# A change to a kernel

A Trainium2 kernel in raw Bass. Each change is traced through the code before it is run; then its result is given, and at the end why.

## The inputs

From the reference program:

~~~python
D_MODEL = 1024
BATCH = 1
SEQ = 512
DEPTH = 1
DEC_BATCH = 1
DEC_SEQ = 32
PAST_LEN = 128
CHUNK = 64
QBLOCK = 128
H_D = 4
DK_D = 64
DV_D = 128
H_R = 4
DK_R = 128
DV_R = 128
MIX_WIDTH = H_D * DV_D + H_R * DV_R
IN_COLS = 2 * H_D * 2 * DK_D + H_D * DV_D + 2 * H_R * DK_R + 2 * H_R * DV_R
N_MEM = 256
H_X = 4
HD_X = D_MODEL // H_X
PEER_HEADS = 8
N_KEYS = 128
N_EXPERTS = N_KEYS * N_KEYS
PEER_TOPK = 16
D_KEY = 256
PEER_BLOCK = 256
EPS = 1e-6
kernel_name = 'hybrid_diffattn_retnet_peer_stream_step'
_drawn_inputs = setup_inputs
def setup_inputs(seed: int = 0) -> dict:
    key = jax.random.key(seed)
    ks = jax.random.split(key, 32)
    nrm = lambda k, shape, s: jax.random.normal(k, shape, jnp.float32) * s
    gain = lambda k, shape: 1.0 + 0.01 * jax.random.normal(k, shape, jnp.float32)
    return {
        'x_prompt': nrm(ks[0], (BATCH, SEQ, D_MODEL), 1.0),
        'x_sample': nrm(ks[1], (DEC_BATCH, DEC_SEQ, D_MODEL), 1.0),
        'mem_prompt': nrm(ks[2], (BATCH, N_MEM, D_MODEL), 1.0),
        'cache_da_k': nrm(ks[3], (DEPTH, DEC_BATCH, PAST_LEN, H_D, 2, DK_D), 1.0),
        'cache_da_v': nrm(ks[4], (DEPTH, DEC_BATCH, PAST_LEN, H_D, DV_D), 1.0),
        'state_ret': nrm(ks[5], (DEPTH, DEC_BATCH, H_R, DK_R, DV_R), 1.0),
        'cache_mem_k': nrm(ks[6], (DEPTH, DEC_BATCH, N_MEM, H_X, HD_X), 1.0),
        'cache_mem_v': nrm(ks[7], (DEPTH, DEC_BATCH, N_MEM, H_X, HD_X), 1.0),
        'g_mix': gain(ks[8], (DEPTH, D_MODEL)),
        'w_in': nrm(ks[9], (DEPTH, D_MODEL, IN_COLS), D_MODEL ** -0.5),
        'lam_q1': nrm(ks[10], (DEPTH, DK_D), 0.1),
        'lam_k1': nrm(ks[11], (DEPTH, DK_D), 0.1),
        'lam_q2': nrm(ks[12], (DEPTH, DK_D), 0.1),
        'lam_k2': nrm(ks[13], (DEPTH, DK_D), 0.1),
        'g_da': gain(ks[14], (DEPTH, H_D, DV_D)),
        'g_ret': gain(ks[15], (DEPTH, H_R, DV_R)),
        'w_out': nrm(ks[16], (DEPTH, MIX_WIDTH, D_MODEL), MIX_WIDTH ** -0.5),
        'g_cross': gain(ks[17], (DEPTH, D_MODEL)),
        'g_mem': gain(ks[18], (DEPTH, D_MODEL)),
        'w_xq': nrm(ks[19], (DEPTH, D_MODEL, D_MODEL), D_MODEL ** -0.5),
        'w_xk': nrm(ks[20], (DEPTH, D_MODEL, D_MODEL), D_MODEL ** -0.5),
        'w_xv': nrm(ks[21], (DEPTH, D_MODEL, D_MODEL), D_MODEL ** -0.5),
        'w_xo': nrm(ks[22], (DEPTH, D_MODEL, D_MODEL), D_MODEL ** -0.5),
        'g_ffn': gain(ks[23], (DEPTH, D_MODEL)),
        'w_pq': nrm(ks[24], (DEPTH, D_MODEL, PEER_HEADS * D_KEY), D_MODEL ** -0.5),
        'peer_k1': nrm(ks[25], (DEPTH, PEER_HEADS, N_KEYS, D_KEY // 2), (D_KEY // 2) ** -0.5),
        'peer_k2': nrm(ks[26], (DEPTH, PEER_HEADS, N_KEYS, D_KEY // 2), (D_KEY // 2) ** -0.5),
        'peer_u': nrm(ks[27], (DEPTH, N_EXPERTS, D_MODEL), D_MODEL ** -0.5),
        'peer_v': nrm(ks[28], (DEPTH, N_EXPERTS, D_MODEL), PEER_HEADS ** -0.5),
        'g_final': gain(ks[29], (D_MODEL,)),
    }
def setup_inputs(seed=0):
    import zlib
    import numpy as np
    out = dict(_drawn_inputs(seed))
    spreads = {}
    factors = {'g_mix': 2.877,
     'lam_q1': 5.719,
     'g_da': 19.953,
     'g_ret': 5.601,
     'g_cross': 8.0,
     'g_mem': 5.785,
     'g_ffn': 29.264,
     'g_final': 34.167,
     'cache_da_k': 7.273,
     'cache_da_v': 8.0}
    for name, (base, spread) in spreads.items():
        noise = np.random.default_rng([zlib.crc32(name.encode()), seed]).standard_normal(out[name].shape)
        drawn = base * np.exp(spread * noise) if base else spread * noise
        out[name] = __import__('jax').numpy.asarray(drawn.astype(out[name].dtype))
    for name, factor in factors.items():
        out[name] = (out[name] * factor).astype(out[name].dtype)
    return out
~~~

## The kernel

This version passes the check below. Parts that the changes do not touch are left out, as marked.

~~~python
from contextlib import ExitStack
import numpy as np
import concourse.bass as bass
from concourse import mybir
ALU = mybir.AluOpType
ACT = mybir.ActivationFunctionType
AX_X = mybir.AxisListType.X
F32 = mybir.dt.float32
F32R = mybir.dt.float32r
BF16 = mybir.dt.bfloat16
U32 = mybir.dt.uint32
P = 128
D = 1024
C = D // P
TP, TS = 512, 32
T = TP + TS
HT = T // 2
TILES = [(0, 128), (128, 128), (256, 128), (384, 128), (512, 32)]
NT = len(TILES)
HEADS = 4
DK = 64
PAST = 128
CHUNK = 64
MEM = 256
# ... lines 25 to 35 left out
MK, MV, XQ = 0, 2, 4
NB_X = 6
SLOTS = 7
# ... lines 39 to 44 left out
N_WO = 7 * HEADS
N_XQ = N_WO + C
N_XO = N_XQ + 2 * HEADS
FRONT = N_XO + C
S_QR, S_MK0, S_KR, S_MK1, S_VR, S_GR, S_MV0 = range(7)
S_MV1, S_QD, S_KD, S_VD = range(4)
RAW_SLOT = {QD: S_QD, KD: S_KD, VD: S_VD, QR: S_QR, KR: S_KR, VR: S_VR, GR: S_GR}
XO_SLOT = [4, 5, 2, 3, 0, 1, 2, 3]
XO_TURN = [HEADS + 5, HEADS + 5] + [2 * HEADS + 3] * 4 + [2 * HEADS + 4] * 2
PQ_TURN = [2 * HEADS + 4, 2 * HEADS + 4, 2 * HEADS + 5, 2 * HEADS + 5]
GROUP = 4
CTOK = 32
NG = TS
# ... lines 58 to 79 left out
STEPS = P // KG
# ... lines 81 to 85 left out
class Plan:
    def __init__(self, nc, start):
        self.nc, self.end, self.start_of = nc, start, {}
    def place(self, name, shape, dt=F32):
        at = -(-self.end // 32) * 32
        self.start_of[name] = at
        self.end = at + (2 if dt == BF16 else 4) * int(np.prod(shape[1:]))
        return self.nc.alloc_sbuf_tensor_at(name, shape, dt, offset=at)
# ... lines 94 to 103 left out
def encoder_step(nc, d):
    with ExitStack() as whole:
# ... lines 106 to 122 left out
        wring = plan.place("wring", [P, SLOTS, C, P])
        bank = [whole.enter_context(nc.psum_tensor(f"bank{b}", [P, 512], F32)) for b in range(8)]
        x_landed = [sem(f"x_landed{p}") for p in range(4)]
        const_landed = sem("const_landed")
        w_landed = [sem(f"w_landed{s}") for s in range(SLOTS)]
# ... lines 128 to 130 left out
        vec, passed = sem("vec_steps"), sem("waits_passed")
        lam_ready = sem("lam_ready")
        out_stored = sem("out_stored")
        in_done, in_taken = sem("in_done"), sem("in_taken")
# ... lines 135 to 139 left out
        dsq_ready, dss_ready, drms_ready, mixed_ready = (
            sem("dsq_ready"), sem("dss_ready"), sem("drms_ready"), sem("mixed_ready"))
# ... lines 142 to 146 left out
        wo_done, wo_taken = sem("wo_done"), sem("wo_taken")
        xo_done, xo_taken = sem("xo_done"), sem("xo_taken")
# ... lines 149 to 153 left out
        xs_ready, xmax_ready, xe_ready, xp_ready, xt_ready, xt_taken, xpv_ready, xpv_taken = (
            sem("xs_ready"), sem("xmax_ready"), sem("xe_ready"), sem("xp_ready"), sem("xt_ready"),
            sem("xt_taken"), sem("xpv_ready"), sem("xpv_taken"))
        mk_stored, mv_stored = sem("mk_stored"), sem("mv_stored")
        unit_done, unit_taken = sem("unit_done"), sem("unit_taken")
        hi_ready, lo_ready = sem("hi_ready"), sem("lo_ready")
# ... lines 160 to 170 left out
        mixed_high, mixed_low, last_low = sem("mixed_high"), sem("mixed_low"), sem("last_low")
# ... lines 172 to 185 left out
        hs = [halves.place(n, [P, C, T], F32R) for n in ("h_hi", "h_lo")]
        us01 = [halves.place(n, [P, 2, C, P], F32R) for n in ("u_hi", "u_lo")]
        front = Plan(nc, halves.end)
# ... lines 189 to 196 left out
        memn = fr("memn", [P, C, MEM])
        hp = fr("hp", [P, NPAR])
        qdT, kdT, qrT, krT, grT = (fr(n, [P, T]) for n in ("qdT", "kdT", "qrT", "krT", "grT"))
        vd, vr, kn = (fr(n, [P, NT, P]) for n in ("vd", "vr", "kn"))
        ck, cv, st_in = fr("ck", [P, PAST]), fr("cv", [P, P]), fr("st_in", [P, P])
        S = fr("S", [P, 2, 2, TP])
# ... lines 203 to 211 left out
        mkT, mv = fr("mkT", [P, 2, MEM]), fr("mv", [P, 2, MEM])
        cmk, cmv = fr("cmk", [P, 2, MEM]), fr("cmv", [P, 2, MEM])
        xqT = fr("xqT", [P, 2, T])
        E = fr("E", [P, 2, MEM])
        eT = fr("eT", [P, MEM])
        xm, xn, xr = (fr(n, [P, 2]) for n in ("xm", "xn", "xr"))
        vT = xqT[:, 0]
# ... lines 219 to 224 stand in the diff
        assert front.end <= ZEROS_AT
        zeros = Plan(nc, ZEROS_AT).place("zeros", [P, ZW])
        first = Plan(nc, halves.end)
        us23 = [first.place(n, [P, 2, C, P], F32R) for n in ("u_hi_2", "u_lo_2")]
        us = [[us01[k][:, q] for q in range(2)] + [us23[k][:, q] for q in range(2)] for k in range(2)]
        late_at = first.end
        spare = Plan(nc, plan.start_of["wring"] + 4 * 4 * C * P)
# ... lines 232 to 263 left out
        ret.end = max(ret.end, late_at + 56 * 1024)
# ... lines 265 to 307 left out
        def half(h):
            return slice(h * HT, (h + 1) * HT)
# ... lines 310 to 315 left out
        NORM_MIX, NORM_MEM, NORM_CROSS, NORM_FFN, NORM_FINAL = range(5)
        H_FINAL = 2 * C
# ... lines 318 to 323 stand in the diff
        def room(i, u):
# ... lines 325 to 330 stand in the diff
            eng.wait_ge(st_stored, 32 + 32 * HEADS)
            eng.wait_ge(mk_stored, 16 + 16 * HEADS)
            eng.wait_ge(mv_stored, 16 + 16 * HEADS)
        @block.sync
        def _(sp):
            for s in (*act_stored, kd_stored, mk_stored, mv_stored):
# ... lines 337 to 344 left out
            def weights(slot, src):
                sp.dma_start(wring[:, slot], src).then_inc(w_landed[slot], 16)
# ... lines 347 to 355 left out
            def head_cache(h):
                sp.dma_start(ck[:], d["cache_k"][h]).then_inc(cache_landed, 16)
                sp.dma_start(cv[:], d["cache_v"][h]).then_inc(cache_landed, 16)
# ... lines 359 to 363 left out
            def store_differential(h, keys, values):
# ... lines 365 to 367 left out
                sp.dma_start(d["vd_out"][h], vd[:, 0:4]).then_inc(vd_stored, 16)
                sp.dma_start(d["vds_out"][h], vd[0:TS, 4]).then_inc(vd_stored, 16)
            def store_memory_keys(i):
                after(in_taken, in_sbuf(i, U_MK1))
                sp.dma_start(d["mk_out"][i], mkT[:]).then_inc(mk_stored, 16)
# ... lines 373 to 452 left out
            def memory_keys(h):
                sp.dma_start(mkT[:], d["mk_out"][h]).then_inc(mk_landed, 16)
            def cached_keys(h):
                sp.dma_start(cmk[:], d["cache_mem_k"][h]).then_inc(cmk_landed, 16)
            def memory_values(h):
                sp.dma_start(mv[:], d["mv_out"][h]).then_inc(mv_landed, 16)
# ... lines 459 to 600 left out
        def _(pool):
            def low(n, slot, dst, hi):
                pool.wait_ge(hi_ready, n + 1)
                pool.tensor_tensor(dst, wring[:, slot], hi.bitcast(F32), ALU.subtract).then_inc(lo_ready, 1)
            def low_block(n, raw, slot):
                low(n, raw, us[1][slot], us[0][slot])
# ... lines 607 to 611 left out
            def low_mixed(first, chunks, to):
                for k, c in enumerate(chunks):
                    pool.wait_ge(mixed_high, first + k + 1)
                    pool.tensor_tensor(to[1][:, c], mixedT[:, c], to[0][:, c].bitcast(F32),
                                       ALU.subtract).then_inc(mixed_low, 1)
# ... lines 617 to 623 left out
            with pool.Fori(0, HEADS - 1) as i:
                of_head(i, VR)
                of_head(i, GR)
                for b in (QD, KD, VD, KR, QR):
# ... lines 628 to 637 stand in the diff
                                       hs[0][:, c, half(0)].bitcast(F32), ALU.subtract).then_inc(first_low, 1)
            low_block(N_XQ, XQ, 0)
            low_block(N_XQ + 1, XQ + 1, 1)
            with pool.Fori(0, HEADS) as i:
                for b in range(2):
# ... lines 643 to 649 stand in the diff
                for j in range(4):
                    low_block(i * 4 + (FRONT + 4 + j), j, j % 2)
# ... lines 652 to 697 left out
            for k in range(KG):
                to, src = slice(NG * k, NG * k + NG), slice(STEPS * k, STEPS * k + STEPS)
                pool.dma_start(eidx[to, P:NROWS], eu[0:NG, src]).then_inc(shuf_landed, 16)
                pool.dma_start(gk[to, P:NROWS], gk_of[0:NG, src]).then_inc(shuf_landed, 16)
                pool.dma_start(aidx[to, P:NROWS], au[0:NG, src]).then_inc(shuf_landed, 16)
# ... lines 703 to 725 left out
        def _(pe):
# ... lines 727 to 740 left out
            def passes(out, whi, wlo, xhi, xlo, first, last):
                pe.matmul(out, whi, xhi, start=first, stop=False)
                pe.matmul(out, whi, xlo, start=False, stop=False)
                return pe.matmul(out, wlo, xhi, start=False, stop=last)
# ... lines 745 to 749 left out
            def halves_ready(n):
                pe.wait_ge(hi_ready, n + 1)
                pe.wait_ge(lo_ready, n + 1)
            def product(out, slot, c, h, first, last, of=hs):
                return passes(out, us[0][slot][:, c], us[1][slot][:, c], of[0][:, c, half(h)],
                              of[1][:, c, half(h)], first, last)
            def as_normed(outs, slot, k, before, done):
                for c in range(C):
                    chunk_normed(k, before, c)
                    for h in range(2):
                        m = product(outs[h][:, 0:HT], slot, c, h, c == 0, c == C - 1)
                        if c == C - 1:
                            m.then_inc(done, 1)
            def as_split(outs, slot, before, done, of, free=False):
                for c in range(C):
                    pe.wait_ge(xl_ready, before + c + 1)
                    for h in range(2):
                        m = product(outs[h][:, 0:HT], slot, c, h, c == 0, c == C - 1, of)
                        if c == C - 1:
                            m.then_inc(done, 1)
                    if free and c < C - 1:
                        m.then_inc(chunk_free, 1)
            def project(i, b, free, first=0):
                halves_ready(block_number(i, b))
                for h in range(2):
                    pe.wait_ge(in_taken, free + h)
                    for c in range(C):
                        m = product(bank[(first + h) % 2][:, 0:HT], HALF_SLOT[b], c, h, c == 0, c == C - 1)
                    m.then_inc(in_done, 1)
            def turn_values(taken, free):
                pe.wait_ge(in_taken, taken)
                pe.wait_ge(in_taken, free)
                for t in range(NT):
                    rows = TILES[t][1]
# ... lines 784 to 794 stand in the diff
                pe.wait_ge(in_taken, room(i, U_MV + b))
                for mt in range(2):
                    for c in range(C):
                        m = pe.matmul(bank[b][:, mt * P:(mt + 1) * P], memn[:, c, mt * P:(mt + 1) * P],
                                      wring[:, slot, c], start=c == 0, stop=c == C - 1)
                m.then_inc(in_done, 1)
# ... lines 801 to 817 left out
            def turn(i, t):
# ... lines 819 to 831 left out
            def values(i, t):
                rows = TILES[t][1]
                pe.wait_ge(at_taken, i * NT + t + 2)
                pe.wait_ge(pv_taken, i * NT + t + 1)
                o = bank[5 + t % 2][:, 0:rows]
                if t < 4:
                    for k in range(t + 1):
                        m = pe.matmul(o, vd[:, k], aT[:, k * P:(k + 1) * P], start=k == 0, stop=k == t)
                else:
                    pe.matmul(o, cv[:], aT[:, 0:rows], start=True, stop=False)
                    m = pe.matmul(o, vd[0:TS, 4], aT[0:TS, P:P + rows], start=False, stop=True)
                m.then_inc(pv_ready, 1)
            def sums(src, ready_sem, value, done):
                pe.wait_ge(ready_sem, value)
                pe.matmul(bank[6][:, 0:HT], ones[:], src[:, 0:HT], start=True, stop=True)
                pe.matmul(bank[7][:, 0:HT], ones[:], src[:, HT:T], start=True, stop=True).then_inc(done, 1)
            def mixer_turn(i, last):
# ... lines 849 to 875 stand in the diff
                    rows = TILES[t][1]
                    out = bank[0][:, t * P:(t + 1) * P] if t < 4 else bank[1][0:rows, 0:P]
# ... lines 878 to 886 left out
                pe.wait_ge(in_taken, in_sbuf(i, U_KT + 1))
                pe.wait_ge(drms_ready, i * 2 + 1)
# ... lines 889 to 892 left out
                m.then_inc(u_ready, 1)
                if not last:
# ... lines 895 to 901 stand in the diff
                for t in range(NT):
                    q0, rows = TILES[t]
# ... lines 904 to 907 left out
                        m = pe.matmul(out, before, qs[:, q0:q0 + rows], start=False, stop=True)
                m.then_inc(ro_ready, 1)
# ... lines 910 to 922 stand in the diff
                    turn_values(in_sbuf(i, U_VD + 1), room(i, U_VDT + 1))
            halves_ready(block_number(0, QD))
            pe.wait_ge(in_taken, 2)
            as_normed(bank[0:2], HALF_SLOT[QD], NORM_MIX, 0, in_done)
            project(0, KD, 3)
            norm_sums(NORM_MEM, MEM)
# ... lines 929 to 952 stand in the diff
                            pe.wait_ge(last_low, 1)
                        elif h == 0:
                            pe.wait_ge(first_low, 1)
# ... lines 956 to 962 stand in the diff
            def crossed_output():
                for h in range(2):
                    for b in range(2):
# ... lines 966 to 972 stand in the diff
                mixer_turn(i, False)
            mixer_turn(HEADS - 1, True)
            mixed_output()
            halves_ready(N_XQ)
            as_split(bank[2:4], 0, 0, x_done, h2)
            norm_sums(NORM_CROSS, T)
            def query_unit(turn, k):
                b, h = k // 2, k % 2
                halves_ready(N_XQ + (turn * 2 + b))
                pe.wait_ge(x_taken, turn * 4 + (k + 1))
# ... lines 983 to 985 left out
            def cross_head(i, last):
                def xscores(t):
                    rows = TILES[t][1]
                    if t >= 2:
                        pe.wait_ge(xe_ready, i * NT + t)
# ... lines 991 to 1009 left out
                def xvalues(t):
# ... lines 1011 to 1019 left out
                    for b in range(2):
                        o = bank[5 + t % 2][:, b * P:b * P + rows]
                        for k in range(2):
# ... lines 1023 to 1034 stand in the diff
                xscores(1)
                next_queries(0)
                for t in range(NT):
# ... lines 1038 to 1052 stand in the diff
            with pe.Fori(0, HEADS - 1) as i:
                cross_head(i, False)
            cross_head(HEADS - 1, True)
            crossed_output()
            def unit(n, j, h, slot):
                pe.wait_ge(unit_taken, n * 2 + (h + 1))
                out = bank[(2 * j + h + 2) % 4][:, 0:HT]
                for c in range(C):
                    m = product(out, slot, c, h, c == 0, c == C - 1)
                m.then_inc(unit_done, 1)
# ... lines 1063 to 1094 left out
            def first_products(g, j, pooled):
                pe.wait_ge(hi_ready, g * GROUP + (FRONT + NPQ + j + 1))
# ... lines 1097 to 1171 left out
        def _(act):
# ... lines 1173 to 1187 left out
            def split_high(slot, landed, dst_slot):
                act.wait_ge(w_landed[slot], landed)
                act.activation(us[0][dst_slot], wring[:, slot], ACT.Copy).then_inc(hi_ready, 1)
            LOADS = {QD: (32, 16), KD: (32, 16), VD: (32, 16), QR: (32, 16), KR: (32, 32),
                     VR: (16, 16), GR: (16, 16)}
            def high_of_head(i, b):
                per_head, first = LOADS[b]
                split_high(RAW_SLOT[b], i * per_head + first, HALF_SLOT[b])
            def high_halves(k):
                for c in range(C):
                    act.wait_ge(hc_ready, C * k + c + 1)
# ... lines 1199 to 1209 stand in the diff
            for s, n in ((in_taken, 2), (at_taken, 1), (ro_copied, 1), (drms_ready, 1), (xe_ready, 1),
                         (x_taken, 2), (xt_taken, 1),
# ... lines 1212 to 1226 left out
            def unit(n, dst, src, fn=ACT.Copy, scale=1.0):
                act.wait_ge(in_done, n)
                act.activation(dst, src, fn, scale=scale).then_inc(in_taken, 1)
# ... lines 1230 to 1235 left out
            def mixer_turn(i, last):
# ... lines 1237 to 1245 left out
                def turned(t):
                    rows = TILES[t][1]
                    act.wait_ge(at_ready, i * NT + (t + 1))
                    if t < 4:
                        a = act.activation(aT[:, 0:(t + 1) * P], bank[4][:, 0:(t + 1) * P], ACT.Copy)
                    else:
# ... lines 1252 to 1260 stand in the diff
                turned(0)
                unit_T(made(i, U_KR), krT, scale=P ** -0.5, first=U_KR)
                high_of_head(i, GR)
                exps(2)
                unit(made(i, U_MK1), mkT[:, 1], bank[U_MK1 % 2][:, 0:MEM])
# ... lines 1266 to 1281 left out
                def memory_values(b):
                    unit(made(i, U_MV + b), mv[:, :, b * P:(b + 1) * P],
                         bank[b][:, 0:MEM].rearrange("p (m n) -> p m n", m=2))
# ... lines 1285 to 1295 left out
                act.wait_ge(in_done, made(i, U_KT + 1))
# ... lines 1297 to 1299 left out
                act.activation(kn[0:TS, 4], bank[1][0:TS, 0:P], ACT.Copy,
                               scale=hp[0:TS, TAIL_S:TAIL_S + 1]).then_inc(in_taken, 2)
# ... lines 1302 to 1310 left out
                act.activation(rmo[:, 0:HT], bank[6][:, 0:HT], ACT.Sqrt, scale=1.0 / (P * sc2), bias=eps[:, 1:2])
                act.activation(rmo[:, HT:T], bank[7][:, 0:HT], ACT.Sqrt, scale=1.0 / (P * sc2),
                               bias=eps[:, 1:2]).then_inc(drms_ready, 1)
# ... lines 1314 to 1320 stand in the diff
                act.wait_ge(oc_ready, i + 1)
                act.activation(sqo[:], ro[:], ACT.Square).then_inc(dsq_ready, 1)
                if not last:
                    unit_T(made(i, U_VD), vT)
# ... lines 1325 to 1331 left out
                act.activation(rmo[:, HT:T], bank[7][:, 0:HT], ACT.Sqrt, scale=1.0 / P,
                               bias=eps[:, 0:1]).then_inc(drms_ready, 1)
# ... lines 1334 to 1337 left out
                else:
                    for h in range(2):
                        act.wait_ge(mixed_ready, 2 + 2 * HEADS + h)
                        act.activation(hs[0][:, MIXED_LAST[1], half(h)], mixedT[:, MIXED_LAST[1], half(h)],
                                       ACT.Copy).then_inc(mixed_high if h else first_high, 1)
# ... lines 1343 to 1349 left out
            roots(NORM_MEM, MEM)
            unit_T(5, vT)
            high_of_head(0, QR)
            unit_rows(7, vd)
# ... lines 1354 to 1361 stand in the diff
                act.wait_ge(x_done, turn * 4 + (k + 1))
                out = bank[h] if b or not first else bank[2 + h]
                act.activation(xq_next[b][:, half(h)], out[:, 0:HT], ACT.Copy).then_inc(x_taken, 1)
            def block_after(turn, b):
                split_high(XQ + b, turn * 16 + 16 * (HEADS + 2), b)
            def cross_head(i, last):
                def xexp(t):
                    rows = TILES[t][1]
                    act.wait_ge(xmax_ready, i * NT + (t + 1))
                    act.activation(E[0:rows, t % 2], bank[2 + t % 2][0:rows, 0:MEM], ACT.Exp,
                                   scale=(D // HEADS) ** -0.5, bias=xn[0:rows, t % 2:t % 2 + 1],
                                   accum_out=xr[0:rows, t % 2:t % 2 + 1]).then_inc(xe_ready, 1)
                def xturned(t):
                    rows = TILES[t][1]
                    act.wait_ge(xt_ready, i * NT + (t + 1))
                    act.activation(eT[:].rearrange("p (k n) -> p k n", k=2)[:, :, 0:rows],
                                   bank[4][:, 0:2 * P].rearrange("p (k n) -> p k n", k=2)[:, :, 0:rows],
                                   ACT.Copy).then_inc(xt_taken, 1)
# ... lines 1380 to 1394 left out
                for t in range(NT):
                    xturned(t)
                    if t + 2 < NT:
                        xexp(t + 2)
                    if t == 0:
# ... lines 1400 to 1405 stand in the diff
                query_unit(0, k, True)
                if k % 2:
                    block_after(0, k // 2)
                if k == 1:
                    roots(NORM_CROSS, T)
                    act.activation(table, eps[:, 0:1], ACT.Exp)
            with act.Fori(0, HEADS - 1) as i:
                cross_head(i, False)
            cross_head(HEADS - 1, True)
# ... lines 1415 to 1422 stand in the diff
                act.activation(dst, wring[:, slot], ACT.Copy).then_inc(hi_ready, 1)
            def gate_exp(unit):
                act.wait_ge(dif_ready, unit + 1)
                mine = gexp[:, slice(*EXP_HEADS[unit])].rearrange("p h t k -> p (h t k)")
                act.activation(mine, mine, ACT.Exp).then_inc(gexp_ready, 1)
            def two_heads(i, first, last):
                for j in range(2):
                    for s in range(2):
                        b = 2 * j + s
                        high(i * 8 + (2 * b + 4), (b + 1) % 4, i * 16 + 16 * (PQ_TURN[(b + 1) % 4] + (b == 3)), us[0][(b + 1) % 2])
                        if last and b == 3:
                            act.wait_ge(hx_ready, C)
                            for c in range(C - 1):
                                act.wait_ge(chunk_free, c + 1)
                                act.activation(hs[0][:, c], hx[c], ACT.Copy).then_inc(xh_ready, 1)
                        for h in range(2):
                            act.wait_ge(unit_done, i * 8 + (4 + 2 * b + h + 1))
                            act.activation(qpT[:, s, half(h)], bank[(2 * b + h + 2) % 4][:, 0:HT],
                                           ACT.Copy).then_inc(unit_taken, 1)
# ... lines 1442 to 1447 left out
                        if last and b == 3:
                            act.activation(hs[0][:, C - 1], hx[C - 1], ACT.Copy).then_inc(xh_ready, 1)
# ... lines 1450 to 1457 left out
                    act.activation(mine[0:TS, :, 4], bank[6][0:TS, 0:2 * P].rearrange("p (s n) -> p s n", s=2),
                                   ACT.Copy, scale=rcol[0:TS, NT - 1:NT]).then_inc(sc_taken, 1)
# ... lines 1460 to 1490 left out
            def w_high(x, s, p):
                act.wait_ge(wf_ready, x + (1 - WEIGHED * GROUP))
                act.activation(w_hi[:, s, 0:ND], wf[:, p], ACT.Copy).then_inc(whi_ready, 1)
            def w_high_made(x):
# ... lines 1495 to 1500 left out
                act.activation(w_hi[:, j, 0:ND], src, ACT.Copy).then_inc(whi_ready, 1)
# ... lines 1502 to 1542 left out
        def _(dve):
# ... lines 1544 to 1598 left out
            def mixer_turn(i, last):
# ... lines 1600 to 1638 left out
                dve.wait_ge(in_taken, in_sbuf(i, U_QR + 1))
# ... lines 1640 to 1660 left out
                dve.wait_ge(drms_ready, i * 2 + 2)
# ... lines 1662 to 1669 left out
                if last:
# ... lines 1671 to 1674 left out
                    dve.wait_ge(drms_ready, i * 2 + 3)
# ... lines 1676 to 1680 left out
                    dve.wait_ge(mixed_high, len(MIXED_EARLY) + 2)
                    dve.tensor_tensor(hs[1][:, c, half(1)], mixedT[:, c, half(1)],
                                      hs[0][:, c, half(1)].bitcast(F32), ALU.subtract).then_inc(last_low, 1)
                    return
                dve.wait_ge(drms_ready, i * 2 + 3)
# ... lines 1686 to 1690 left out
            with dve.Fori(0, HEADS - 1) as i:
                mixer_turn(i, False)
            mixer_turn(HEADS - 1, True)
            def low_of_x(k, highs, c, to):
                dve.wait_ge(xh_ready, highs + c + 1)
# ... lines 1696 to 1707 stand in the diff
                        add_squares(C * k + c, T, c % 2)
# ... lines 1709 to 1715 stand in the diff
                dve.wait_ge(x_taken, turn * 4 + 2 * b + 2 + 2)
                dve.tensor_tensor(xqT[:, b], (qrT, krT)[b][:], rms[:], ALU.mult).then_inc(xq_ready, 1)
            queries(0, 0)
            queries(0, 1)
            def cross_head(i, last):
                step.restart()
                def xmax(t):
                    rows = TILES[t][1]
                    dve.wait_ge(xs_ready, i * NT + (t + 1))
                    step.link(dve.tensor_reduce(xm[0:rows, t % 2:t % 2 + 1], bank[2 + t % 2][0:rows, 0:MEM],
                                                AX_X, ALU.max))
                    dve.tensor_scalar(xn[0:rows, t % 2:t % 2 + 1], xm[0:rows, t % 2:t % 2 + 1],
                                      -(D // HEADS) ** -0.5, None, ALU.mult).then_inc(xmax_ready, 1)
                def xnorm(t):
                    rows = TILES[t][1]
                    dve.wait_ge(xe_ready, i * NT + (t + 2))
                    r = xr[0:rows, t % 2:t % 2 + 1]
                    step.link(dve.reciprocal(r, r))
                    dve.tensor_scalar(E[0:rows, t % 2], E[0:rows, t % 2], r, None, ALU.mult).then_inc(xp_ready, 1)
                def xoutput(t):
                    rows = TILES[t][1]
                    dve.wait_ge(xpv_ready, i * NT + (t + 1))
                    dve.tensor_scalar(mixedT[:, bass.ds(i * 2, 2), tile_cols(t)],
                                      bank[5 + t % 2][:, 0:2 * P].rearrange("p (b n) -> p b n", b=2)[:, :, 0:rows],
# ... lines 1740 to 1760 stand in the diff
            dve.wait_ge(rcol_ready, 1)
            dve.reciprocal(rcol[:, 0:NT - 1], rcol[:, 0:NT - 1])
            dve.reciprocal(rcol[0:TS, NT - 1:NT], rcol[0:TS, NT - 1:NT]).then_inc(rcol_ready, 1)
            for c in range(C):
                dve.scalar_tensor_tensor(out=hx[c], in0=xT[:, c], scalar=gains[:, NORM_FFN, c:c + 1], in1=rms[:],
# ... lines 1766 to 1778 left out
            def low(n, s):
                dve.wait_ge(hi_ready, n + (FRONT + NPQ + 1))
                dve.tensor_tensor(us[1][s], wring[:, s], us[0][s].bitcast(F32), ALU.subtract).then_inc(low_ready, 1)
# ... lines 1782 to 1829 left out
            def gates_of(unit):
                dve.wait_ge(gexp_ready, unit + 1)
# ... lines 1832 to 1859 left out
            waiting, unit = None, 0
            for p in range(PH):
# ... lines 1862 to 1874 left out
                if p + 1 == EXP_HEADS[unit][1]:
                    assert waiting is None and lows <= GROUP * EXP_AFTER[unit] + 4
                    dve.sem_inc(dif_ready, 1)
                    waiting, unit = unit, unit + 1
# ... lines 1879 to 1890 left out
            for rows, t, of in SPARSE:
                to = gk_of[rows] if of else gk[:, 0:P]
# ... lines 1893 to 1981 left out
def kernel(**inputs):
# ... lines 1983 to 2057 left out
    vd = o["vd_out"].transpose(2, 1, 0, 3).reshape(TP, HEADS, P)
# ... lines 2059 to 2063 left out
~~~

## The check

Each version is built for the chip and then run in the instruction-level simulator with its race detector on. The run must end, and the outputs must be finite and agree with the reference within bounds. A version can fail by a data race, a semaphore race, a deadlock, NaN or inf, wrong values, a read of memory that it has not written, or a refusal by the build. The simulator fills memory that was never written with NaN and refuses most reads of bytes that still belong to an earlier tile.

## Change 1, to the kernel above

~~~diff
--- before.py
+++ after.py
@@ -219,6 +219,9 @@
         over_mem = Plan(nc, front.start_of["memT"])
         h2 = [over_mem.place("h2_hi", [P, C, T], F32R)]
         assert over_mem.end <= front.start_of["kdT"]
+        over_values = Plan(nc, front.start_of["vd"])
+        third = [over_values.place(n, [P, C, P], F32R) for n in ("third_hi", "third_lo")]
+        assert over_values.end <= front.start_of["cv"]
         over_S = Plan(nc, front.start_of["S"])
         h2.append(over_S.place("h2_lo", [P, C, T], F32R))
         assert over_S.end <= front.start_of["st"]
@@ -318,6 +321,10 @@
         MIXED_EARLY = [c for c in range(C) if c % HEADS < HEADS - 1]
         MIXED_LAST = [HEADS - 1, 2 * HEADS - 1]
         CROSS_EARLY, CROSS_LAST = list(range(2 * (HEADS - 1))), [2 * HEADS - 2, 2 * HEADS - 1]
+        MIXED_BANK = {(0, 0): 0, (0, 1): 1, (1, 0): 2, (1, 1): 3}
+        CROSS_BANK = {(0, 0): 0, (0, 1): 1, (1, 0): 7, (1, 1): 3}
+        UNITS_AT = {0: (0, 3), ("turn", 0): (3, 3), ("values", 0): (3, 5), ("values", 1): (5, 8),
+                    2: (8, 12), 3: (12, 16), ("turn", 4): (16, 18)}
         OUTPUT_DONE = {(0, 0): 1, (1, 0): 2, (0, 1): 3, (1, 1): 4}
         def made(i, u):
             return i * TURN + (U_FIRST + u + 1)
@@ -325,6 +332,11 @@
             return i * TURN + (U_FIRST + u + 1)
         def in_sbuf(i, u):
             return i * TURN + (U_FIRST + u + 3)
+        OUT_SLOT = [0, 1, 2, 0, 1, 2, 0, 1, 0, 1]
+        OUT_FREE = [None, None, None, 3, 4, 6, 8, 10, 14, 16]
+        OUT_STEP = [3, 4, 5, 6, 7, None, 8, 9]
+        def out_halves(b):
+            return [third[k][:] if OUT_SLOT[b] == 2 else us[k][OUT_SLOT[b]] for k in range(2)]
         def results_stored(eng):
             eng.wait_ge(kd_stored, 16 + 16 * HEADS)
             eng.wait_ge(vd_stored, 32 + 32 * HEADS)
@@ -628,10 +640,14 @@
                     of_head(i + 1, b)
             of_head(HEADS - 1, VR)
             of_head(HEADS - 1, GR)
+            def low_out(n, b, slot):
+                hi, lo = out_halves(b)
+                low(n + b, slot, lo, hi)
             for b in range(C):
-                low_block(N_WO + b, (b + 1) % 4, b % 2)
+                low_out(N_WO, b, (b + 1) % 4)
                 if b == 1:
                     low_mixed(0, MIXED_EARLY, hs)
+                elif b == 2:
                     pool.wait_ge(first_high, 1)
                     c = MIXED_LAST[1]
                     pool.tensor_tensor(hs[1][:, c, half(0)], mixedT[:, c, half(0)],
@@ -643,7 +659,7 @@
                     low_block(i * 2 + (N_XQ + 2 + b), XQ + b, b)
             low_mixed(C, CROSS_EARLY, h2)
             for b in range(2, C):
-                low_block(N_XO + b, XO_SLOT[b], b % 2)
+                low_out(N_XO, b, XO_SLOT[b])
             for j in range(4):
                 low_block(FRONT + j, j, j % 2)
             with pool.Fori(0, NPQ // 4 - 2) as i:
@@ -784,11 +800,10 @@
                     out = bank[0][:, t * P:(t + 1) * P] if t < 4 else bank[1][0:rows, 0:P]
                     m = pe.transpose(out, vT[:, tile_cols(t)], ident[:])
                 m.then_inc(in_done, 2)
-            def memory_keys(i, u, slot):
+            def memory_keys(i, to, slot):
                 pe.wait_ge(w_landed[slot], i * 32 + 32)
-                pe.wait_ge(in_taken, room(i, u))
                 for c in range(C):
-                    m = pe.matmul(bank[u % 2][:, 0:MEM], wring[:, slot, c], memn[:, c], start=c == 0, stop=c == C - 1)
+                    m = pe.matmul(to[:, 0:MEM], wring[:, slot, c], memn[:, c], start=c == 0, stop=c == C - 1)
                 m.then_inc(in_done, 1)
             def memory_values(i, b, slot, turn):
                 pe.wait_ge(w_landed[slot], turn)
@@ -849,27 +864,29 @@
                 pe.wait_ge(in_taken, in_sbuf(i, -5))
                 pe.wait_ge(ro_copied, i + 1)
                 scores(i, 0)
-                memory_keys(i, U_MK0, S_MK0)
+                pe.wait_ge(drms_ready, i * 2 + 1)
+                memory_keys(i, bank[7], S_MK0)
                 project(i, QR, room(i, U_QR), first=U_QR)
                 scores(i, 1)
                 turn(i, 0)
                 project(i, KR, room(i, U_KR), first=U_KR)
                 scores(i, 2)
                 values(i, 0)
-                memory_keys(i, U_MK1, S_MK1)
+                pe.wait_ge(in_taken, room(i, U_MK1))
+                memory_keys(i, bank[U_MK1 % 2], S_MK1)
                 turn(i, 1)
                 project(i, VR, room(i, U_VR))
                 scores(i, 3)
                 values(i, 1)
                 turn(i, 2)
                 turn_values(in_sbuf(i, U_VR + 1), room(i, U_VRT + 1))
+                values(i, 2)
                 project(i, GR, room(i, U_GR))
                 scores(i, 4)
-                values(i, 2)
                 memory_values(i, 0, S_MV0, i * 16 + 16)
                 turn(i, 3)
+                memory_values(i, 1, S_MV1, i * 32 + 32)
                 values(i, 3)
-                memory_values(i, 1, S_MV1, i * 32 + 32)
                 turn(i, 4)
                 pe.wait_ge(in_taken, room(i, U_KT + 1))
                 for t in range(NT):
@@ -895,7 +912,7 @@
                     project(i + 1, QD, room(i, U_QD))
                 else:
                     pe.wait_ge(mixed_low, len(MIXED_EARLY))
-                    begin_output(N_WO, 0, 0, MIXED_EARLY, hs)
+                    begin_output(N_WO, 0, 0, MIXED_EARLY, hs, MIXED_BANK)
                 pe.wait_ge(st_ready, i + 1)
                 sums(sqo, dsq_ready, i * 2 + 1, dss_ready)
                 pe.wait_ge(im_ready, i + 1)
@@ -910,13 +927,13 @@
                 if not last:
                     project(i + 1, KD, room(i, U_KD))
                 else:
-                    begin_output(N_WO, 0, 1, MIXED_EARLY, hs)
+                    begin_output(N_WO, 0, 1, MIXED_EARLY, hs, MIXED_BANK)
                 pe.wait_ge(drms_ready, i * 2 + 2)
                 sums(ro, ro_copied, i + 2, mean_ready)
                 if not last:
                     project(i + 1, VD, room(i, U_VD))
                 else:
-                    begin_output(N_WO, 1, 0, MIXED_EARLY[:4], hs)
+                    begin_output(N_WO, 1, 0, MIXED_EARLY[:4], hs, MIXED_BANK)
                 pe.wait_ge(oc_ready, i + 1)
                 sums(sqo, dsq_ready, i * 2 + 2, dss_ready)
                 if not last:
@@ -929,24 +946,23 @@
             project(0, VD, 5)
             turn_values(2 + 6, 8)
             pe.wait_ge(h_ready, 2 * C)
-            def begin_output(n, b, h, chunks, of):
+            def begin_output(n, b, h, chunks, of, to):
                 halves_ready(n + b)
                 for c in chunks:
-                    product(bank[2 * b + h][:, 0:HT], b, c, h, c == 0, False, of)
-            def output_unit(n, taken, done, b, slot, h, of):
-                halves_ready(b + n)
-                pe.wait_ge(taken, b * 2 + (h + 1))
-                for c in range(C):
-                    m = product(bank[h][:, 0:HT], slot, c, h, c == 0, c == C - 1, of)
-                m.then_inc(done, 1)
+                    product(bank[to[b, h]][:, 0:HT], b, c, h, c == 0, False, of)
             def output_projection(n, taken, done, of):
-                with pe.Fori(0, C // 2 - 1) as i:
-                    for slot in range(2):
-                        for h in range(2):
-                            output_unit(n, taken, done, i * 2 + (2 + slot), slot, h, of)
+                for b in range(2, C):
+                    halves_ready(n + b)
+                    whi, wlo = out_halves(b)
+                    for h in range(2):
+                        pe.wait_ge(taken, b * 2 + (h + 1))
+                        for c in range(C):
+                            m = passes(bank[h][:, 0:HT], whi[:, c], wlo[:, c], of[0][:, c, half(h)],
+                                       of[1][:, c, half(h)], c == 0, c == C - 1)
+                        m.then_inc(done, 1)
             def mixed_output():
-                begin_output(N_WO, 1, 0, MIXED_EARLY[4:], hs)
-                begin_output(N_WO, 1, 1, MIXED_EARLY, hs)
+                begin_output(N_WO, 1, 0, MIXED_EARLY[4:], hs, MIXED_BANK)
+                begin_output(N_WO, 1, 1, MIXED_EARLY, hs, MIXED_BANK)
                 for k, c in enumerate(MIXED_LAST):
                     for h in range(2):
                         if k == 0:
@@ -956,7 +972,7 @@
                         else:
                             pe.wait_ge(last_low, 2)
                         for b in range(2):
-                            m = product(bank[2 * b + h][:, 0:HT], b, c, h, False, k == 1, hs)
+                            m = product(bank[MIXED_BANK[b, h]][:, 0:HT], b, c, h, False, k == 1, hs)
                             if k == 1:
                                 m.then_inc(wo_done, 1)
                 output_projection(N_WO, wo_taken, wo_done, hs)
@@ -966,7 +982,7 @@
                         for k, c in enumerate(CROSS_LAST):
                             if h == 0 and b == 0:
                                 pe.wait_ge(last_low, 3 + k)
-                            m = product(bank[2 * b + h][:, 0:HT], b, c, h, False, k == 1, h2)
+                            m = product(bank[CROSS_BANK[b, h]][:, 0:HT], b, c, h, False, k == 1, h2)
                         m.then_inc(xo_done, 1)
                 output_projection(N_XO, xo_taken, xo_done, h2)
             with pe.Fori(0, HEADS - 1) as i:
@@ -1023,12 +1039,17 @@
                             m = pe.matmul(o, src[:, k, b * P:(b + 1) * P], eT[:, k * P:k * P + rows],
                                           start=k == 0, stop=k == 1)
                     m.then_inc(xpv_ready, 1)
+                EARLY_UNITS = [(c, b, h) for c in CROSS_EARLY for b, h in ((0, 0), (0, 1), (1, 0))]
+                EARLY_UNITS += [(c, 1, 1) for c in CROSS_EARLY]
+                def begin_units(first, end):
+                    for c, b, h in EARLY_UNITS[first:end]:
+                        pe.wait_ge(mixed_low, len(MIXED_EARLY) + c + 1)
+                        begin_output(N_XO, b, h, [c], h2, CROSS_BANK)
                 def next_queries(k):
                     if not last:
                         query_unit(i + 1, k)
-                    elif k >= 2:
-                        pe.wait_ge(mixed_low, len(MIXED_EARLY) + len(CROSS_EARLY))
-                        begin_output(N_XO, 0, k - 2, CROSS_EARLY, h2)
+                    else:
+                        begin_units(*UNITS_AT[k])
                 pe.wait_ge(xq_ready, i * 2 + 2)
                 pe.wait_ge(xe_ready, i * NT + 1)
                 xscores(0)
@@ -1038,15 +1059,18 @@
                     xturn(t)
                     if t + 2 < NT:
                         xscores(t + 2)
-                    if t == 0:
+                    if t == 0 and not last:
                         next_queries(1)
                     if t == 2 or t == 3:
                         next_queries(t)
-                    if t == 4 and last:
-                        begin_output(N_XO, 1, 0, CROSS_EARLY, h2)
+                    if last and (t == 0 or t == 4):
+                        begin_units(*UNITS_AT["turn", t])
                     xvalues(t)
+                    if last and t < 2:
+                        begin_units(*UNITS_AT["values", t])
                 if last:
-                    begin_output(N_XO, 1, 1, CROSS_EARLY, h2)
+                    pe.wait_ge(xe_ready, i * NT + 5)
+                    begin_units(18, 24)
             pe.wait_ge(wo_taken, 2 * C + 2)
             for k in range(2, 4):
                 query_unit(0, k)
@@ -1199,11 +1223,20 @@
                     act.activation(hs[0][:, c], mixedT[:, c], ACT.Copy).then_inc(hhi_ready, 1)
             def high_mixed(c, to=hs):
                 act.activation(to[0][:, c], mixedT[:, c], ACT.Copy).then_inc(mixed_high, 1)
+            def out_high(slot, landed, b):
+                act.wait_ge(w_landed[slot], landed)
+                act.activation(out_halves(b)[0], wring[:, slot], ACT.Copy).then_inc(hi_ready, 1)
+            OUT_WO = {b: ((b + 1) % 4, 16 * (2 * HEADS + 1 + b // 4)) for b in range(2, C)}
+            OUT_XO = {b: (XO_SLOT[b], 16 * XO_TURN[b]) for b in range(2, C)}
+            for b in range(2):
+                OUT_WO[C + b] = (XQ + b, 16 * (HEADS + 1))
+            OUT_XO[C], OUT_XO[C + 1] = (0, 16 * PQ_TURN[0]), None
             def output_highs(k, taken, done, blocks, to):
                 for m in range(C):
-                    if blocks[m] is not None:
-                        act.wait_ge(done, OUTPUT_DONE[m, 1] if m < 2 else 2 * (m + 1))
-                        split_high(*blocks[m], m % 2)
+                    b = OUT_STEP[m]
+                    if b is not None and blocks[b] is not None:
+                        act.wait_ge(done, OUT_FREE[b])
+                        out_high(*blocks[b], b)
                     act.wait_ge(taken, 2 * m + 4)
                     act.activation(to[0][:, m], xT[:, m], ACT.Copy, scale=gains[:, k, m:m + 1]).then_inc(xh_ready, 1)
                     squares(C * k + m, xT[:, m], T, m % 2)
@@ -1252,9 +1285,9 @@
                         act.activation(aT[:, 0:rows], bank[4][:, 0:rows], ACT.Copy)
                         a = act.activation(aT[0:TS, P:P + rows], bank[4][0:TS, P:P + rows], ACT.Copy)
                     a.then_inc(at_taken, 1)
+                act.wait_ge(mk_stored, i * 16 + 16)
+                unit(made(i, U_MK0), mkT[:, 0], bank[7][:, 0:MEM])
                 exps(0)
-                act.wait_ge(mk_stored, i * 16 + 16)
-                unit(made(i, U_MK0), mkT[:, 0], bank[U_MK0 % 2][:, 0:MEM])
                 unit_T(made(i, U_QR), qrT, first=U_QR)
                 high_of_head(i, VR)
                 exps(1)
@@ -1314,7 +1347,9 @@
                 act.wait_ge(ro_ready, i + 1)
                 act.activation(ro[:, 0:TP], bank[2][:], ACT.Copy)
                 act.activation(ro[:, TP:T], bank[3][:, 0:TS], ACT.Copy).then_inc(ro_copied, 1)
-                if not last:
+                if last:
+                    out_high(*OUT_WO[2], 2)
+                else:
                     act.wait_ge(kd_stored, i * 16 + 32)
                     unit_T(made(i, U_KD), kdT)
                     high_of_head(i + 1, KR)
@@ -1354,8 +1389,7 @@
             with act.Fori(0, HEADS - 1) as i:
                 mixer_turn(i, False)
             mixer_turn(HEADS - 1, True)
-            blocks = [((b + 1) % 4, 16 * (2 * HEADS + 1 + b // 4)) for b in range(2, C)]
-            output_highs(NORM_CROSS, wo_taken, wo_done, blocks + [(XQ + b, 16 * (HEADS + 1)) for b in range(2)], h2)
+            output_highs(NORM_CROSS, wo_taken, wo_done, OUT_WO, h2)
             xq_next = (qrT, krT)
             def query_unit(turn, k, first=False):
                 b, h = k // 2, k % 2
@@ -1400,6 +1434,8 @@
                         next_queries(1)
                     if t == 2 or t == 3:
                         next_queries(t)
+                    if t == 2 and last:
+                        out_high(*OUT_XO[2], 2)
                     if t % 2 and not last:
                         block_after(i + 1, t // 2)
             for k in range(4):
@@ -1415,8 +1451,7 @@
             act.wait_ge(xpv_taken, 2 + HEADS * NT)
             for c in CROSS_LAST:
                 high_mixed(c, h2)
-            blocks = [(XO_SLOT[b], 16 * XO_TURN[b]) for b in range(2, C)]
-            output_highs(NORM_FFN, xo_taken, xo_done, blocks + [(0, 16 * PQ_TURN[0]), None], hs)
+            output_highs(NORM_FFN, xo_taken, xo_done, OUT_XO, hs)
             def high(free, slot, landed, dst):
                 act.wait_ge(w_landed[slot], landed)
                 act.wait_ge(unit_done, free)
@@ -1696,12 +1731,12 @@
                 dve.scalar_tensor_tensor(out=to[1][:, c], in0=xT[:, c], scalar=gains[:, k, c:c + 1],
                                          in1=to[0][:, c].bitcast(F32), op0=ALU.mult,
                                          op1=ALU.subtract).then_inc(xl_ready, 1)
-            def residual(k, done, taken, highs, to):
+            def residual(k, done, taken, highs, to, banks):
                 for b in range(C):
                     for h in range(2):
                         dve.wait_ge(done, OUTPUT_DONE[b, h] if b < 2 else 2 * b + h + 1)
                         x = xT[:, b, half(h)]
-                        out = bank[2 + h] if b == 1 else bank[h]
+                        out = bank[banks[b, h]] if b < 2 else bank[h]
                         dve.tensor_tensor(x, out[:, 0:HT], x, ALU.add).then_inc(taken, 1)
                     for c in ([b - 1] if b else []) + ([b] if b == C - 1 else []):
                         low_of_x(k, highs, c, to)
@@ -1709,7 +1744,7 @@
             def inverse_rms(k):
                 dve.wait_ge(rms_ready, k + 1)
                 step.link(dve.reciprocal(rms[:], rms[:]))
-            residual(NORM_CROSS, wo_done, wo_taken, 0, h2)
+            residual(NORM_CROSS, wo_done, wo_taken, 0, h2, MIXED_BANK)
             inverse_rms(NORM_CROSS)
             no_squares()
             def queries(turn, b):
@@ -1740,21 +1775,29 @@
                                       1.0, None, ALU.mult).then_inc(xpv_taken, 1)
                 xmax(0)
                 xmax(1)
-                for t in range(NT):
-                    xnorm(t)
-                    if t + 2 < NT:
-                        xmax(t + 2)
-                    if t >= 3 and not last:
-                        queries(i + 1, t - 3)
-                    if t >= 1:
-                        xoutput(t - 1)
-                xoutput(NT - 1)
+                xnorm(0)
+                xmax(2)
+                xnorm(1)
+                xnorm(2)
+                xoutput(0)
+                xmax(3)
+                xoutput(1)
+                xmax(4)
+                xnorm(3)
+                if not last:
+                    queries(i + 1, 0)
+                xoutput(2)
+                xnorm(4)
+                if not last:
+                    queries(i + 1, 1)
+                xoutput(3)
+                xoutput(4)
             with dve.Fori(0, HEADS - 1) as i:
                 cross_head(i, False)
             cross_head(HEADS - 1, True)
             for k, c in enumerate(CROSS_LAST):
                 low_last(c, C + len(CROSS_EARLY) + k + 1, h2)
-            residual(NORM_FFN, xo_done, xo_taken, C, hs)
+            residual(NORM_FFN, xo_done, xo_taken, C, hs, CROSS_BANK)
             results_stored(dve)
             step.restart()
             inverse_rms(NORM_FFN)
~~~

### Trace

1. The diff in order.
- `third_hi`/`third_lo`, [P, C, P], laid from `vd` up to `cv`.
- `MIXED_BANK`, `CROSS_BANK`, `UNITS_AT`, `OUT_SLOT`, `OUT_FREE`, `OUT_STEP`, `out_halves`: output blocks rotate over three half slots.
- Pool: `low_out`; the `first_high` work moves from b == 1 to b == 2.
- PE mixer: MK0 goes to bank 7 behind `drms_ready`; `values(i, 2)` and `memory_values(i, 1)` move earlier.
- PE output: bank maps; the projection is unrolled over b = 2..7.
- PE cross: early units are spread, using banks 0, 1, 7, 3.
- Act: `out_high`, new `output_highs`, MK0 taken before `exps(0)`, one early `out_high` in the last mixer turn and one in the last cross head.
- DVE: bank map in `residual`; cross head reordered.

2. Space under `third`. Each half is 8*128*4 = 4096 B, so 8192 B together. `vd`, `vr`, `kn` take 5*128*4 = 2560 B each, 7680 B, and `ck` takes 512 B, 8192 B in all. `cv` starts exactly there and the assertion holds. `third_hi` covers all of `vd` and 1536 B of `vr`; `third_lo` covers the rest of `vr`, then `kn` and `ck`.

3. MK0 in bank 7. Does an older reader remain? `drms_ready` starts at 1 and gains 2 a head, so `i * 2 + 1` is 1, 3, 5, 7: the preceding head's roots are finished. The mean read by DVE precedes `oc_ready`, which PE awaited before the second `sums` of `sqo`. At head 0, `roots(NORM_MEM, MEM)` precedes `unit_T(5, vT)` on Act, and PE waits on `in_taken`. The QR second half awaits MK0 taken, so later `sums` into bank 7 follow the Act read. Banks 0 and 1 keep their `room` waits. Closed.

4. Act order at MK0. PE issues `scores(i, 0)`, MK0, then QR; Act now takes MK0 before `exps(0)`. MK0 needs no exponential of this head, and `mk_stored >= i*16+16` concerns the previous head's store. No cycle is visible. The neighbouring orders for moved `values(i, 2)` and `memory_values(i, 1)` fall partly in Act and DVE lines left out; the PE keeps `turn(i, 2)` and `turn(i, 3)` ahead of them.

5. Three-slot rotation. Blocks 0..9 use slots 0,1,2,0,1,2,0,1,0,1. PE's first done order is (0,0), (1,0), (0,1), (1,1), so block 0 is free at 3 and block 1 at 4. Block 5 waits 6, the end of block 2; block 6 waits 8; block 7 waits 10; block 8 waits 14, the end of block 6; block 9 waits 16. First trip m = 0 splits block 3; middle m = 3 splits block 6, needing done 8; PE reaches that after `taken` 8, which is both halves of block 2. Last m = 7 needs done 16, with block 7 split at m = 4. DVE's `low_of_x` trails by one chunk, so there is no circular wait.

6. Pool. With block 2 on Pool before `first_high`, can it stall? Act issues `out_high(*OUT_WO[2], 2)` before the later `first_high` activation, so Pool's order matches. `low_mixed` is still before it. Closed.

7. Cross early units. Block halves N_XO and N_XO+1 come from `block_after(i + 1, ...)` at i = 2, ready for the last head. `EARLY_UNITS` has 18 + 6 entries, and ranges 0-3, 3-5, 5-8, 8-12, 12-16, 16-18, 18-24 cover it once. Start at c == 0 comes first in each bank. Banks 0 and 1: `xq_ready` covers every query copy. Bank 7 was last read by the cross roots. Bank 3: `xe_ready >= i*NT+5`, with one initial count, means `xexp(3)` has read it. The Act positions of the early highs are partly left out.

8. DVE cross order. `xmax(3)` rewrites `xn` column 1 after `xnorm(1)` saw `xexp(1)`; `xmax(4)` rewrites column 0 after `xnorm(2)`. PE reaches `xscores(3)` from `xturn(1)` and `xvalues(0)`, needing only `xnorm(1)`. `xscores(4)` needs `xturn(2)`, after `xnorm(2)`, and `xvalues(1)`. `xvalues(2)` needs `xoutput(0)`, already issued before `xmax(4)`. `queries(i + 1, ...)` follow `xmax(4)`, so `xqT` has been read. The order advances.

9. Who still reads the bytes of `third` at its first write? In the last mixer turn Act copies `ro`, increments `ro_copied`, then calls `out_high(*OUT_WO[2], 2)`. That waits only `w_landed[3] >= 16*(2*4+1) = 144`, then writes `third_hi`. PE's readers are ordered: differential values and the retention matmuls precede `ro_ready`, which Act awaited. `kn`, `vr` and `ck` thus close, the Pool write following through `hi_ready`.

10. One reader of `vd` is not PE: `sp.dma_start(d["vd_out"][h], vd[:, 0:4]).then_inc(vd_stored, 16)`, with a second DMA for `vd[0:TS, 4]`. Which wait orders head 3's stores before the Act write? The removed condition was `if not last`, whose printed wait concerns `kd_stored`. The new `if last` branch has no store wait. A wait needed to refill `vd` for head i + 1 would have no purpose in the last turn. The printed full count, `vd_stored >= 32 + 32 * HEADS`, stands in `results_stored`, which DVE runs only after `residual(NORM_FFN, ...)`.

11. Could `w_landed[3]` imply it? The weight load is a DMA issued from SP, as is the store. The Trainium skill's DMA page says two DMAs on the same engine or queue are not ordered in completion, and that the completion semaphore is the ordering available. Landed weights say nothing about the store's reads across its engines. `ro_ready` comes from PE, whose printed chain contains no `vd_stored`. SP and Act lines left out could hold another wait, but none is printed, and the change adds none.

12. Forecast. The slot counts, bank maps and cross order close; the early `third_hi` write over `vd`, while the last head's `vd_out` stores are not shown complete, is the first exposed fault. It is an SBUF race between DMA read and Act write, even if the store usually finishes early. The uncertainty is a wait in an unprinted line.

Verdict before the run: it fails with a data race (chance of passing: 37 in 100).

### Result

The version passed the check. It also gave the right result on a Trainium2 chip.

## Why change 1 passed

A near version failed with a data race:

~~~text
PsumBankConflict: PSUM bank conflict (core 0): PE WRITE(bank2) and the earlier DVE READ(bank2) both use PSUM bank 2, partitions 0-31, and nothing orders them: the earlier instruction is DVE instruction #418 and engine PE is only synchronized with DVE instructions through #415.
Prior Instruction I-10261 : DVE TensorReduce wait:S[xs_ready]>=16 out=[dt.float32@xm_107_set:[[2, 128], [1, 1]]] in=[dt.float32@bank2_set:[[512, 128], [1, 256]]] op=AluOpType.max axis=AxisListType.X  update:S[vec_steps]++1
[cut]
~~~

From that version to this one (the hunks that bear on the fault; 6 others are left out):

~~~diff
--- before.py
+++ after.py
@@ -322,4 +322,6 @@
         MIXED_LAST = [HEADS - 1, 2 * HEADS - 1]
         CROSS_EARLY, CROSS_LAST = list(range(2 * (HEADS - 1))), [2 * HEADS - 2, 2 * HEADS - 1]
+        MIXED_BANK = {(0, 0): 0, (0, 1): 1, (1, 0): 2, (1, 1): 3}
+        CROSS_BANK = {(0, 0): 0, (0, 1): 1, (1, 0): 7, (1, 1): 3}
         UNITS_AT = {0: (0, 3), ("turn", 0): (3, 3), ("values", 0): (3, 5), ("values", 1): (5, 8),
                     2: (8, 12), 3: (12, 16), ("turn", 4): (16, 18)}
@@ -945,8 +947,8 @@
             turn_values(2 + 6, 8)
             pe.wait_ge(h_ready, 2 * C)
-            def begin_output(n, b, h, chunks, of):
+            def begin_output(n, b, h, chunks, of, to):
                 halves_ready(n + b)
                 for c in chunks:
-                    product(bank[2 * b + h][:, 0:HT], b, c, h, c == 0, False, of)
+                    product(bank[to[b, h]][:, 0:HT], b, c, h, c == 0, False, of)
             def output_projection(n, taken, done, of):
                 for b in range(2, C):
@@ -981,5 +983,5 @@
                             if h == 0 and b == 0:
                                 pe.wait_ge(last_low, 3 + k)
-                            m = product(bank[2 * b + h][:, 0:HT], b, c, h, False, k == 1, h2)
+                            m = product(bank[CROSS_BANK[b, h]][:, 0:HT], b, c, h, False, k == 1, h2)
                         m.then_inc(xo_done, 1)
                 output_projection(N_XO, xo_taken, xo_done, h2)
@@ -1038,9 +1040,10 @@
                                           start=k == 0, stop=k == 1)
                     m.then_inc(xpv_ready, 1)
-                EARLY_UNITS = [(c, b, h) for c in CROSS_EARLY for b in range(2) for h in range(2)]
+                EARLY_UNITS = [(c, b, h) for c in CROSS_EARLY for b, h in ((0, 0), (0, 1), (1, 0))]
+                EARLY_UNITS += [(c, 1, 1) for c in CROSS_EARLY]
                 def begin_units(first, end):
                     for c, b, h in EARLY_UNITS[first:end]:
                         pe.wait_ge(mixed_low, len(MIXED_EARLY) + c + 1)
-                        begin_output(N_XO, b, h, [c], h2)
+                        begin_output(N_XO, b, h, [c], h2, CROSS_BANK)
                 def next_queries(k):
                     if not last:
@@ -1067,4 +1070,5 @@
                         begin_units(*UNITS_AT["values", t])
                 if last:
+                    pe.wait_ge(xe_ready, i * NT + 5)
                     begin_units(18, 24)
             pe.wait_ge(wo_taken, 2 * C + 2)
@@ -1728,10 +1732,10 @@
                                          in1=to[0][:, c].bitcast(F32), op0=ALU.mult,
                                          op1=ALU.subtract).then_inc(xl_ready, 1)
-            def residual(k, done, taken, highs, to):
+            def residual(k, done, taken, highs, to, banks):
                 for b in range(C):
                     for h in range(2):
                         dve.wait_ge(done, OUTPUT_DONE[b, h] if b < 2 else 2 * b + h + 1)
                         x = xT[:, b, half(h)]
-                        out = bank[2 + h] if b == 1 else bank[h]
+                        out = bank[banks[b, h]] if b < 2 else bank[h]
                         dve.tensor_tensor(x, out[:, 0:HT], x, ALU.add).then_inc(taken, 1)
                     for c in ([b - 1] if b else []) + ([b] if b == C - 1 else []):
@@ -1794,5 +1798,5 @@
             for k, c in enumerate(CROSS_LAST):
                 low_last(c, C + len(CROSS_EARLY) + k + 1, h2)
-            residual(NORM_FFN, xo_done, xo_taken, C, hs)
+            residual(NORM_FFN, xo_done, xo_taken, C, hs, CROSS_BANK)
             results_stored(dve)
             step.restart()
~~~

The easiest break was the last cross head. `xscores(0)` and `xscores(1)` fill banks 2 and 3, and `next_queries(0)` then issues early units 0 to 2. In the near version the third unit was (0, 1, 0), written to `bank[2 * b + h]`, which is bank 2. The message names PE's write to bank 2 against a DVE `TensorReduce` waiting `xs_ready`>=16. With i = 3 and NT = 5 that is 15 + 0 + 1, so it is `xmax(0)`. The PE waits there, on `mixed_low` and in `halves_ready`, do not cover that read.

The passing code puts (1, 0) in bank 7 through `CROSS_BANK`. It was last read by `roots(NORM_CROSS, T)`, which precedes `xq_ready`. Bank 2 is not in that map.

Bank 3 still serves (1, 1), but those units come last, behind `pe.wait_ge(xe_ready, i * NT + 5)`. That is 20: one initial count, 15 from three heads, and four from this head. So `xexp(3)`, and `xmax(3)` before it, have read bank 3.

`residual` reads the same map. The rule is the PSUM page's and the message's: two engines must not meet unordered in one bank and quadrant.

The trace in hindsight. Step 12 went wrong. Step 10's sentence "The new `if last` branch has no store wait." is true of the branch, but step 12 turned it into a race. Step 10 assumed that a `vd_stored` wait "would have no purpose in the last turn". A wait need not stand in that branch: `act.wait_ge(mk_stored, i * 16 + 16)` shows Act taking a store wait in every head, the last included. The printed lines left this open and did not show a race; the run reported none. The printed lines do not settle which wait orders the `vd_out` stores before the `third_hi` write.

Step 11 is sound that queue order does not order the completion of two DMAs. Its sentence "Landed weights say nothing about the store's reads across its engines." goes too far: the same DMA page says that, within one queue of one engine, when a later descriptor completes an earlier one has finished reading, though not writing. The hazard here is the store's read of `vd`; whether the stores stand ahead of that weight load on the queue is not printed. Step 7 reached the risk that really failed nearby and closed banks 0, 1, 7 and 3 correctly; it did not say that bank 2 had been dropped from the map. The counts in steps 5, 8 and 9 recount correctly.

To carry over. When matmuls are started early between score tiles, match each unit's bank against the score reads still open at that point, and count the semaphore that releases the bank. A missing store wait in one branch does not by itself show a race when the stores could be awaited elsewhere in the turn.
